# Hybrid mLSTM/HGRN mixer followed by a top-4 routed expert layer

A Trainium2 kernel in Tile, and a series of changes to it. Each change is traced through the code, then its result is given.

The front part normalises and projects the tokens, runs the mLSTM and HGRN mixers, adds their output to `x2` and routes each of the 256 tokens to four of 32 experts. The expert loop then runs e from 0 to 32: `dispatch` gathers up to 64 tokens per expert for a pair of experts, `expert` runs the two weight stages as a generator that the loop advances step by step, and `combine` adds the gated `YP` rows of finished pairs to `x2`. Weights stream through tiles of 16 KiB per partition that `slot()` takes in rotation from four ring pools, while PSUM holds the tags `pu`, `pt` and `pd` with one buffer each and `pm` with three. `finale` applies the last RMS norm and stores `out`; a `tc.If` body handles tokens beyond an expert's 64 slots and then stores again. The scheduler orders all engines by the recorded reads and writes of tiles and by the release of tile slots.

## The inputs

The reference program's inputs, by name, type and shape:

~~~text
x: float32 [1, 256, 1024]
c: float32 [1, 1024]
ctx: float32 [1, 256, 1024]
c_ctx: float32 [1024]
w_ada: float32 [1, 1024, 6144]
b_ada: float32 [1, 6144]
norm1_g: float32 [1, 1024]
w_in: float32 [1, 1024, 4112]
mlstm_conv: float32 [1, 3, 3, 512]
mlstm_gate_b: float32 [1, 4, 4]
mlstm_norm_g: float32 [1, 512]
hgrn_conv: float32 [1, 3, 3, 1024]
hgrn_f_b: float32 [1, 2, 512]
hgrn_lb_raw: float32 [1, 512]
hgrn_norm_g: float32 [1, 512]
w_out: float32 [1, 1024, 1024]
norm2_g: float32 [1, 1024]
router_w: float32 [1, 1024, 32]
router_b: float32 [1, 32]
w_gu: float32 [1, 32, 1024, 2048]
b_gu: float32 [1, 32, 2048]
w_down: float32 [1, 32, 1024, 1024]
b_down: float32 [1, 32, 1024]
final_g: float32 [1024]
~~~

## The kernel

This version passes the check below. Parts that the changes do not touch are left out, as marked.

~~~python
from contextlib import ExitStack
import numpy as np
import concourse.bass as bass
import concourse.tile as tile
from concourse import mybir
from concourse._compat import with_exitstack
FT = mybir.dt.float32
FR = mybir.dt.float32r
BF = mybir.dt.bfloat16
I32 = mybir.dt.int32
U8 = mybir.dt.uint8
AF = mybir.ActivationFunctionType
OP = mybir.AluOpType
AX = mybir.AxisListType
EPS = 1e-6
D = 1024
T = 256
NE = 32
CAP = 64
NR, NR2, NR3, NR4 = 3, 3, 2, 1
SP = 3
@with_exitstack
def tile_hybrid_backbone(
    ctx: ExitStack, tc: tile.TileContext,
    x, c, cx, c_ctx, w_ada, b_ada, norm1_g, w_in, ml_conv, ml_gate_b, ml_norm_g,
    hg_conv, hg_f_b, hg_lb, hg_norm_g, w_out, norm2_g, router_w, router_b,
    w_gu, b_gu, w_down, b_down, final_g, out,
):
    nc = tc.nc
# ... lines 30 to 32 left out
    PSUM = bass.MemoryType.PSUM
    def bcast(src, n):
        return bass.AP(tensor=src.tensor, offset=src.offset, ap=[[0, 128], [1, n]])
    consts = ctx.enter_context(tc.tile_pool(name="consts", bufs=1))
    ring = ctx.enter_context(tc.tile_pool(name="ring", bufs=NR))
    keep = ctx.enter_context(tc.tile_pool(name="keep", bufs=1))
    front = ExitStack()
    split = front.enter_context(tc.tile_pool(name="split", bufs=SP))
    fc = front.enter_context(tc.tile_pool(name="fc", bufs=1))
    ident = consts.tile([128, 128], FT)
    jp = fc.tile([128, 128], I32)
    nc.gpsimd.iota(jp, pattern=[[1, 128]], base=0, channel_multiplier=-1)
    dve.tensor_scalar(ident, jp, 0.0, None, op0=OP.is_equal)
    ones = fc.tile([128, 128], FT)
    dve.memset(ones, 1.0)
    one_c = consts.tile([128, 1], FT)
    dve.memset(one_c, 1.0)
    tri = fc.tile([128, 128], FT)
    dve.tensor_scalar(tri, jp, 0.0, None, op0=OP.is_gt)
    islot = consts.tile([128, CAP], FT)
    nc.gpsimd.iota(islot, pattern=[[1, CAP]], base=0, channel_multiplier=0,
                   allow_small_or_imprecise_dtypes=True)
    gate = keep.tile([128, 2, NE], FT)
    posm = keep.tile([128, 2, NE], FT)
    bgT = keep.tile([128, NE * 16], FT)
    cnt_i = keep.tile([1, NE + 1], I32)
    evac_i = [0]
    def evac(o, i):
        evac_i[0] += 1
        if evac_i[0] % 4:
            act(o, i, AF.Copy)
        else:
            dve.tensor_copy(o, i)
    ahead = 100
    def halves(src, behind=()):
        wh = split.tile([128, 1024], FR, name="wh")
        wl = split.tile([128, 1024], FR, name="wl")
        with tc.high_priority(min(ahead, tc.cur_priority)), ExitStack() as st_:
            for i in behind:
                st_.enter_context(tc.issue_after(i.ins))
            act(wh, src, AF.Copy)
            dve.tensor_sub(wl, src, wh.bitcast(FT))
        return wh, wl
    def rsqrt(o, ssq, n, pool, tiles=None):
        v, w, t = tiles or [pool.tile(list(o.shape), FT, name=f"rs{i}", bufs=2) for i in range(3)]
        dve.tensor_scalar(v, ssq, 1.0 / n, EPS, op0=OP.mult, op1=OP.add)
        dve.tensor_scalar(t.bitcast(I32), v.bitcast(I32), 1, None, op0=OP.logical_shift_right)
        dve.tensor_scalar(w, v, -0.5, None, op0=OP.mult)
        dve.tensor_scalar(o.bitcast(I32), t.bitcast(I32), -1.0, float(0x5F3759DF), op0=OP.mult, op1=OP.add)
        for _ in range(3):
            if o.shape[-1] == 1 and len(o.shape) == 2:
                dve.scalar_tensor_tensor(t, o, w, o, op0=OP.mult, op1=OP.mult)
            else:
                dve.tensor_mul(t, o, o)
                dve.tensor_mul(t, t, w)
            dve.scalar_tensor_tensor(o, t, 1.5, o, op0=OP.add, op1=OP.mult)
    rings = [(ring, NR)]
    loaded = [0]
    def slot():
        pools = [p for p, n in rings for _ in range(n)]
        loaded[0] += 1
        return pools[(loaded[0] - 1) % len(pools)].tile([128, 4096], FT, name="w")
    def load_blocks(w, r0, n, c0):
        v = slot().rearrange("p (a f) -> p a f", a=n)
        nc.sync.dma_start(v, w[r0:r0 + 128 * n, c0:c0 + 4096 // n].rearrange("(a p) f -> p a f", p=128))
        return v
    def load_rows(w, r0, n, parts=1):
        v = slot().rearrange("p (a f) -> p a f", a=n)
        src = w[r0:r0 + 128 * n, :].rearrange("(p a) f -> p a f", a=n)
        for i in range(parts):
            q = slice(i * n // parts, (i + 1) * n // parts)
            nc.sync.dma_start(v[:, q], src[:, q])
        return v
    def load_in(*c0):
        v = slot().rearrange("p (j a f) -> p j a f", j=2, a=8)
        for j in range(2):
            nc.sync.dma_start(v[:, j], w_in[0, :, c0[j]:c0[j] + 256].rearrange("(a p) f -> p a f", p=128))
        return v[:, 0], v[:, 1]
    sel = fc.tile([128, 2, NE], FT, name="sel")
    pj = front.enter_context(tc.tile_pool(name="pj", bufs=4, space=PSUM))
    ms = front.enter_context(tc.tile_pool(name="ms", bufs=1, space=PSUM))
    def bank(one=False):
        return ms.tile([128, 512], FT, name="t", bufs=1) if one else ms.tile([128, 512], FT, name="m", bufs=3)
    fo = front.enter_context(tc.tile_pool(name="fo", bufs=1))
    n2r = fo.tile([128, 512], FT, name="n2r")
    add1 = fo.tile([128, 1], FT, name="add1")
    shc = fo.tile([128, 8], FT, name="shc")
    dr = ctx.enter_context(tc.tile_pool(name="dr", bufs=1, space=bass.MemoryType.DRAM))
    scr = dr.tile([2, 2 * D], FT, name="scr")
    hss = fo.tile([128, 2, 8], FT, name="hss")
    hr = fo.tile([128, 2, 8], FT, name="hr")
    R = 36
    right_m = ExitStack()
    fm = right_m.enter_context(tc.tile_pool(name="fm", bufs=1, side="right"))
    yh = fm.tile([128, 2, 512], FT, name="yh")
    mk = fm.tile([128, 2, 512], FT, name="mk")
    mq = fm.tile([128, 2, 256], FT, name="mq")
    bcol = fm.tile([128, 9, R], FT, name="bcol")
    NM = fm.tile([R, 256], FT, name="NM")
    mv = fm.tile([128, 4, 4, 130], FT, name="mv")
    right = ExitStack()
    ph = right.enter_context(tc.tile_pool(name="ph", bufs=1, side="right"))
    hh = ph.tile([128, 8, 512], FR, name="hh")
    hl = ph.tile([128, 8, 512], FR, name="hl")
    front_x = ExitStack()
    px = front_x.enter_context(tc.tile_pool(name="px", bufs=1, side="right"))
    stc = px.tile([16, 128], FT, name="stc")
    nc.scalar.dma_start(stc[0:8], c[0].rearrange("(b p) -> b p", p=128))
    nc.scalar.dma_start(stc[8:16], c_ctx.rearrange("(b p) -> b p", p=128))
    xin = px.tile([128, 4, D], FT, name="xin")
    for a in (2, 3, 0, 1):
        nc.sync.dma_start(xin[:, a], (x[0] if a > 1 else cx[0])[128 * (a % 2):128 * (a % 2) + 128])
    st = px.tile([128, 2, 128], FT, name="st")
    nc.gpsimd.memset(st, 0.0)
    r = 0
    col = {}
    def stage(name, src, j=0):
        nonlocal r
        n = src.shape[0]
        nc.gpsimd.dma_start(st[r:r + n, j, :], src)
        col[name] = r
        r += n
# ... lines 155 to 163 left out
    gb = fc.tile([128, 1], FT, name="gb")
# ... lines 165 to 167 left out
    wgp = px.tile([128, 8, 32], FT, name="wgp")
# ... lines 169 to 174 left out
    ptr = bank()
    nc.tensor.transpose(ptr[:, 0:16], stc, ident[0:16, 0:16])
    silc = fc.tile([128, 16], FT, name="silc")
    act(silc, ptr[:, 0:16], AF.Sigmoid)
    silr = fc.tile([128, 8, 32], FT, name="silr")
    nc.gpsimd.memset(silr, 0.0)
    dve.tensor_mul(silr[:, :, 0:2], silc.rearrange("p (w k) -> p k w", w=2), ptr[:, 0:16].rearrange("p (w k) -> p k w", w=2))
    ss = fc.tile([128, 4], FT, name="ss")
    r1 = fc.tile([128, 4], FT, name="r1")
    hT = px.tile([128, 8, 512], FT, name="hT")
    for g in (1, 0):
        for a in (2 * g, 2 * g + 1):
            act(hT[:, 2 * a:2 * a + 2].rearrange("p k t -> p (k t)"), xin[:, a], AF.Square, accum_out=ss[:, a:a + 1])
        rsqrt(r1[:, 2 * g:2 * g + 2], ss[:, 2 * g:2 * g + 2], D, fc)
        for a in (2 * g, 2 * g + 1):
            dve.tensor_scalar(xin[:, a], xin[:, a], r1[:, a:a + 1], None, op0=OP.mult)
    for k in range(8):
        pb = bank()
        for a in range(4):
            nc.tensor.transpose(pb[:, a * 128:(a + 1) * 128], xin[:, a, k * 128:(k + 1) * 128], ident)
        (act(hT[:, k, :], pb, AF.Copy) if k % 2 else dve.tensor_copy(hT[:, k, :], pb))
    ptr = bank()
    nc.tensor.transpose(ptr[:, 0:128], st[:, 0, :], ident)
    nc.tensor.transpose(ptr[:, 128:256], st[:, 1, :], ident)
    cols = fc.tile([128, 256], FT, name="cols")
    dve.tensor_copy(cols, ptr[:, :256])
    hc0 = 128 + col["hc"]
    sel16 = px.tile([128, 16], FT, name="sel16")
    dve.tensor_reduce(sel16, ident.rearrange("p (j r) -> p r j", r=32)[:, 0:16], axis=AX.X, op=OP.add)
    sel4 = px.tile([128, 128], FT, name="sel4")
    nc.gpsimd.memset(sel4, 0.0)
    dve.tensor_copy(sel4.rearrange("p (g r) -> p g r", g=4)[:, :, 0:4], sel16.rearrange("p (g h) -> p g h", g=4))
    def gemv(gp, qs):
        pa = pj.tile([128, 512], FT, name="pj")
        for q in qs:
            w = load_blocks(w_ada[0], 256 * q, 2, 2 * D * gp)
            for i in range(2):
                for j in range(4):
                    mm(pa[32 * j:32 * j + 32, :], silr[:, 2 * q + i], w[:, i, j * 512:(j + 1) * 512],
                       start=(q == qs[0] and i == 0), stop=(q == qs[-1] and i == 1))
        return pa
    def columns(p_, row):
        for i in range(4):
            nc.tensor.transpose(p_[:, i * 128:(i + 1) * 128], row[:, i * 128:(i + 1) * 128], ident)
        return p_.rearrange("p (c j r) -> p j c r", c=4, j=4)
    pa = gemv(0, range(4))
    arow = px.tile([128, 512], FT, name="arow")
    arow_ = act(arow, pa, AF.Copy)
    mod = fc.tile([128, 16, 2], FT, name="mod")
# ... lines 224 to 226 left out
    gain = fc.tile([128, 8, 2], FT, name="gain")
# ... lines 228 to 230 left out
    def quarter(w, i):
        return w[:, 4 * i:4 * i + 4, :].rearrange("p a f -> p (a f)")
    last_p = [None]
    def proj_cols(w, t0s, parts=None):
        ps = [pj.tile([128, 512], FT, name="pj") for _ in t0s]
# ... lines 236 to 246 left out
    def proj_tok(w, tiles):
        ps = [pj.tile([128, 512], FT, name="pj") for _ in range(len(tiles) // 2)]
# ... lines 249 to 260 left out
    def conv_silu(ps, t0, taps, dst=None, scale=1.0):
        pre = fw.tile([128, 512], FT, name="pre")
        ac = fw.tile([128, 512], FT, name="ac")
# ... lines 264 to 284 left out
    def queued(ins):
        return tc.issue_after(ins[-1].ins)
# ... lines 287 to 300 left out
    lbw = fc.tile([128, 4], FT, name="lbw")
    lb0 = fc.tile([128, 4], FT, name="lb0")
    lb1 = fc.tile([128, 4], FT, name="lb1")
# ... lines 304 to 310 left out
    sx = px.tile([128, 128], I32, name="sx")
    nc.gpsimd.iota(sx, pattern=[[1, 128]], base=0, channel_multiplier=0)
    sy = px.tile([128, 128], I32, name="sy")
    nc.gpsimd.iota(sy, pattern=[[0, 128]], base=0, channel_multiplier=1)
    dve.tensor_tensor(sx, sx, sy, op=OP.bitwise_xor)
    lmask = fc.tile([128, 7, 128], U8, name="lmask")
# ... lines 317 to 324 left out
    gq = px.tile([128, 512], FT, name="gq")
# ... lines 326 to 329 left out
    def rev(ap):
        return ap.rearrange("p (a t) -> p a t", a=2)[:, :, ::-1]
    fs = ExitStack()
    cp = fs.enter_context(tc.tile_pool(name="cp", bufs=1, reuse_waits="tile"))
    fw = fs.enter_context(tc.tile_pool(name="fw", bufs=2, reuse_waits="tile"))
    nc.gpsimd.memset(mv[:, :, :, 128:130], 1.0)
    big = cp.tile([128, 4, 2, 256], FT, name="hsT").rearrange("p a h t -> p (a h) t")
    WW = cp.tile([128, 4, 512], FT, name="WW")
    ig, fg, t0_, blk = [big[0:R, 2 * i:2 * i + 2].rearrange("p a t -> p (a t)") for i in range(4)]
    F_ = fw.tile([128, 512], FT, name="kl")[0:R]
    u_ = WW[0:R, 3]
    BB = WW[0:R, 0:3].rearrange("p a t -> p (a t)")[:, 0:1152].rearrange("p (a t) -> p a t", t=128)
    MM = cp.tile([128, 2, 258], FT, name="sc")
# ... lines 343 to 358 left out
    umax = fc.tile([R, 4], FT, name="umax")
    dve.tensor_reduce(umax, u_.rearrange("p (b t) -> p b t", b=4), axis=AX.X, op=OP.max)
    gtot = fc.tile([R, 4], FT, name="gtot")
    dve.tensor_copy(gtot, F_[:, 127:512:128])
    mst = fc.tile([R, 4], FT, name="mst")
# ... lines 364 to 371 left out
    gs = fc.tile([R, 8], FT, name="gs")
# ... lines 373 to 393 left out
    def hgrn_inputs(hp, wf, first=None):
        fgt = cp.tile([128, 2, 2, 512], FT, name="fgt", bufs=2)
        hq = cp.tile([128, 2, 256], FT, name="hq", bufs=2)
        hv = cp.tile([128, 4, 256], FT, name="hv", bufs=2)
# ... lines 398 to 418 left out
    def hgrn_scan(hp, fgt, hq, hv):
        hsT = cp.tile([128, 4, 2, 256], FT, name="hsT")
        WW = cp.tile([128, 4, 512], FT, name="WW")
        K0 = fw.tile([128, 512], FT, name="kl")
# ... lines 423 to 431 left out
        def four(p):
            return p.rearrange("p (h a t) -> p h a t", h=2, a=2)
# ... lines 434 to 441 left out
        while m <= 128:
            bi = 128 // m
            if m <= 64:
                kl = fw.tile([128, 512], FT, name="kl")
                ql = fw.tile([128, 512], FT, name="ql")
# ... lines 447 to 468 left out
            def part(j, i):
                if m == 1:
                    return WW[:, j:j + 2].rearrange("p d (h b i) -> p d h b i", h=2, i=2)[:, :, :, :, i]
                return WW[:, j:j + 2].rearrange("p d (b i j) -> p d b i j", i=2, j=m)[:, :, :, i]
            def tot(i):
                if m == 1:
                    return Tm[:, :, :, i::2]
                return Tm[:, :, i::2].unsqueeze(3).to_broadcast([128, 2, 2 * bi, m])
# ... lines 477 to 486 left out
            if m < 128:
                tn = fw.tile([128, 2, 2 * bi], FT, name=f"tn{m}", bufs=1)
# ... lines 489 to 496 left out
        sc = cp.tile([128, 2, 258], FT, name="sc")
# ... lines 498 to 524 left out
    def rows(gp, half):
        if half == 0:
            ars[gp] = t = fo.tile([128, 512], FT, name="ar")
# ... lines 528 to 537 left out
    def mlstm_qk():
        m0 = col["mc"]
        w = load_in(0, 256)
        for b in range(4):
            if b % 2 == 0:
                ps = proj_cols(w[b // 2], (256, 256) if b == 0 else (0, 0))
            taps = lambda t, b=b: cols[:, m0 + 4 * t + b:m0 + 4 * t + b + 1]
            if b < 2:
                conv_silu(ps[b % 2], 256, taps, mq[:, b], scale=64 ** -0.5)
            else:
                conv_silu(ps[b % 2], 0, taps, mk[:, b - 2])
    def mlstm_v():
        w = load_in(512, 768)
        for i in range(2):
            ps = proj_tok(w[i], (0, 1, 2, 3))
            for j in range(2):
                act(mv[:, 2 * j:2 * j + 2, 2 * i:2 * i + 2, 0:128], ps[j].rearrange("p a (h d) -> p a h d", h=2), AF.Copy)
    def out_gate(c0, f0, silu):
        w = load_in(c0, c0 + 256)
        for i in range(2):
            ps = proj_tok(w[i], (2, 3))[0]
            o = og[:, :, f0 + 256 * i:f0 + 256 * i + 256]
            if silu:
                act(o, ps, AF.Sigmoid)
                dve.tensor_mul(o, o, ps)
            else:
                act(o, ps, AF.Copy)
# ... lines 565 to 574 left out
    ep = front.enter_context(tc.tile_pool(name="ep", bufs=1, reuse_waits="tile"))
    hT2 = ep.tile([128, 2, 8, 128], FT, name="hT2")
    bgs = ep.tile([128, 512], FT, name="bgs")
    sh2 = ep.tile([128, D], FT, name="sh2")
    nc.gpsimd.dma_start(sh2, bcast(scr[0, D:2 * D], D))
    rw = ep.tile([128, 8, NE], FT, name="rw")
    nc.gpsimd.dma_start(rw, router_w[0].rearrange("(a p) e -> p a e", p=128))
    rb = ep.tile([128, NE], FT, name="rb")
    nc.gpsimd.dma_start(rb, bcast(router_b, NE))
    lg = ep.tile([128, 2, NE], FT, name="lg")
    top = ep.tile([128, 2, 8], FT, name="top")
    eq = ep.tile([128, 2, NE], FT, name="eq")
    ce = ep.tile([128, 2, NE], FT, name="ce")
    cg = ep.tile([128, 2], FT, name="cg")
    nm = ep.tile([128, 2], FT, name="nm")
    gsum = ep.tile([128, 2], FT, name="gsum")
    mx = ep.tile([1, 1], FT, name="mx")
    rst = [[ep.tile([128, 1], FT, name=f"rt{i}", bufs=2) for i in range(3)] for _ in range(2)]
    mixed = ExitStack()
    ey = mixed.enter_context(tc.tile_pool(name="ey", bufs=1, reuse_waits="tile"))
    ym = ey.tile([128, 2, 512], FT, name="ym")
    yTh = ey.tile([128, 4, T], FR, name="yTh")
    yTl = ey.tile([128, 4, T], FR, name="yTl")
    og = ey.tile([128, 2, D], FT, name="og")
    def normed(a, hs):
        yy = ym if hs[0] == 0 else yh
        sqj = ey.tile([128, 128], FT, name="sqj")
        for h in hs:
            act(sqj, yy[:, a, (h % 4) * 128:(h % 4 + 1) * 128], AF.Square, accum_out=hss[:, a, h:h + 1])
        rsqrt(hr[:, a, hs[0]:hs[-1] + 1], hss[:, a, hs[0]:hs[-1] + 1], 128, ey)
        for h in hs:
            s = slice((h % 4) * 128, (h % 4 + 1) * 128)
            dve.scalar_tensor_tensor(yy[:, a, s], yy[:, a, s], hr[:, a, h:h + 1], og[:, a, h * 128:(h + 1) * 128], op0=OP.mult, op1=OP.mult)
    fp = fs.enter_context(tc.tile_pool(name="dp", bufs=1, reuse_waits="tile"))
    idb = fp.tile([128, 128], BF, name="idb")
    dve.tensor_copy(idb, ident)
    mneg = fp.tile([128, 2, 4, 128], BF, name="mneg")
# ... lines 612 to 614 left out
    msT = fp.tile([128, 4, 4, 256], FT, name="msT")
# ... lines 616 to 625 left out
    def mlstm(tau):
        for d_ in range(2):
            B = 2 + (tau if d_ == 0 else 1 - tau)
# ... lines 629 to 637 left out
            AT = {}
            for b, (kt, ci) in enumerate(keys_):
                pn = pns[b == B]
                for hp in range(2):
                    E_ = fp.tile([128, 2, 128], FT, name="E_", bufs=11)
# ... lines 643 to 647 left out
            for hp in range(2):
# ... lines 649 to 653 left out
                dn = fp.tile([128, 2], FT, name="dn", bufs=2)
# ... lines 655 to 665 left out
    def halved(k, s, ps, name):
        g = cols[:, 128 + col[name] + k:128 + col[name] + k + 1]
        act(yTh[:, k, s], ps, AF.Copy, scale=g)
        dve.scalar_tensor_tensor(yTl[:, k, s], ps, g, yTh[:, k, s].bitcast(FT), op0=OP.mult, op1=OP.subtract)
    def through(a, k, wh, wl, n, start=False):
        s, f = slice(a * 128, (a + 1) * 128), slice(n * 512, (n + 1) * 512)
        mm(po_[a][n], yTh[:, k, s], wh[:, f], start=start, stop=False)
        mm(po_[a][n], yTh[:, k, s], wl[:, f], start=False, stop=False)
        mm(po_[a][n], yTl[:, k, s], wh[:, f], start=False, stop=False)
    def gated(a):
        normed(a, range(4))
        p_ = bank(True)
        for k in range(4):
            nc.tensor.transpose(p_[:, k * 128:(k + 1) * 128], ym[:, a, k * 128:(k + 1) * 128], ident)
        for k in range(3):
            halved(k, slice(a * 128, (a + 1) * 128), p_[:, k * 128:(k + 1) * 128], "mg")
        act(hT2[:, a, 3], p_[:, 384:512], AF.Copy, scale=cols[:, 128 + col["mg"] + 3:128 + col["mg"] + 4])
    def project(a):
        for n in range(2):
            f = slice(n * 512, (n + 1) * 512)
            for k in range(3):
                through(a, k, *wo[k], n)
            last_e[0] = mm(po_[a][n], hT2[:, a, 3], wo[3][:, f], start=False, stop=True)
            dve.tensor_mul(h2[:, a, f], po_[a][n], g1b[:, f])
            dve.tensor_add(x2[:, a, f], x2[:, a, f], h2[:, a, f])
            dve.tensor_mul(h2[:, a, f], x2[:, a, f], sc2[:, f])
            act(po_[a][n], x2[:, a, f], AF.Square, accum_out=ss[:, 2 * n + a:2 * n + a + 1])
    def finish(a):
        for k in range(0, 8, 4):
            p_ = bank()
            for i in range(4):
                nc.tensor.transpose(p_[:, i * 128:(i + 1) * 128], h2[:, a, (k + i) * 128:(k + i + 1) * 128], ident)
            act(hT2[:, a, k:k + 4], p_.rearrange("p (i t) -> p i t", i=4), AF.Copy)
        dve.tensor_add(ss[:, a:a + 1], ss[:, a:a + 1], ss[:, 2 + a:3 + a])
        rsqrt(r1[:, a:a + 1], ss[:, a:a + 1], D, None, rst[a])
        pl = bank()
        for k in range(8):
# ... lines 703 to 705 left out
        dve.max(top[:, a], lg[:, a])
        dve.tensor_scalar(sel[:, a], lg[:, a], v4, None, op0=OP.is_gt)
        dve.tensor_reduce(cg[:, a:a + 1], sel[:, a], axis=AX.X, op=OP.add)
        dve.tensor_scalar(cg[:, a:a + 1], cg[:, a:a + 1], -1.0, 4.0, op0=OP.mult, op1=OP.add)
        dve.tensor_scalar(eq[:, a], lg[:, a], v4, None, op0=OP.is_equal)
        dve.tensor_tensor_scan(ce[:, a], eq[:, a], eq[:, a], 0.0, op0=OP.add, op1=OP.bypass)
        dve.scalar_tensor_tensor(eq[:, a], ce[:, a], cg[:, a:a + 1], eq[:, a], op0=OP.is_le, op1=OP.mult)
        dve.tensor_add(sel[:, a], sel[:, a], eq[:, a])
        dve.tensor_scalar(nm[:, a:a + 1], top[:, a, 0:1], -1.0, None, op0=OP.mult)
        act(gate[:, a], lg[:, a], AF.Exp, bias=nm[:, a:a + 1])
        dve.scalar_tensor_tensor(gate[:, a], gate[:, a], 1.0, sel[:, a], op0=OP.mult, op1=OP.mult,
                                 accum_out=gsum[:, a:a + 1])
        dve.reciprocal(gsum[:, a:a + 1], gsum[:, a:a + 1])
        dve.tensor_scalar(gate[:, a], gate[:, a], gsum[:, a:a + 1], None, op0=OP.mult)
    def norm2(a):
        for n in range(2):
            f = slice(n * 512, (n + 1) * 512)
            if a == 0:
                nc.gpsimd.tensor_scalar(h2[:, a, f], h2[:, a, f], r1[:, a:a + 1], None, op0=OP.mult)
                nc.gpsimd.tensor_add(h2[:, a, f], h2[:, a, f], sh2[:, f])
            else:
                dve.scalar_tensor_tensor(h2[:, a, f], h2[:, a, f], r1[:, a:a + 1], sh2[:, f], op0=OP.mult, op1=OP.add)
    out_gate(3600, 512, True)
    rows(2, 1)
    for a in range(2):
        normed(a, range(4, 8))
    for k in range(0, 4, 2):
        p_ = pj.tile([128, 512], FT, name="pj")
        for i in range(2):
            for a in range(2):
                nc.tensor.transpose(p_[:, (2 * i + a) * 128:(2 * i + a + 1) * 128],
                                    yh[:, a, (k + i) * 128:(k + i + 1) * 128], ident)
        for i in range(2):
            halved(k + i, slice(0, T), p_[:, 256 * i:256 * i + 256], "hg")
    mlstm(0)
    mlstm(1)
    out_gate(1024, 0, False)
    p_ = bank(True)
    for k in range(8):
        mm(p_[:, 0:NE], shc[:, k:k + 1].to_broadcast([128, 128]), rw[:, k], start=(k == 0), stop=(k == 7))
# ... lines 746 to 751 left out
    po_ = [[pj.tile([128, 512], FT, name="pj") for _ in range(2)] for _ in range(2)]
# ... lines 753 to 761 left out
    lp = mixed.enter_context(tc.tile_pool(name="lp", bufs=1, reuse_waits="tile"))
    g1b, sc2 = [lp.tile([128, D], FT, name=f"row{i}") for i in range(2)]
# ... lines 764 to 766 left out
    keep2 = ctx.enter_context(tc.tile_pool(name="keep2", bufs=1, side="right", reuse_waits="tile"))
    x2 = keep2.tile([128, 2, D], FT)
    h2 = keep2.tile([128, 2, D], FT)
    g2b = keep2.tile([128, D], FT)
    nc.gpsimd.dma_start(x2, x[0].rearrange("(a p) d -> p a d", p=128))
    nc.gpsimd.dma_start(g2b, bcast(scr[1, D:2 * D], D))
    nc.gpsimd.dma_start(bgs, b_gu[0].rearrange("e (b f) -> (e b) f", f=512))
    rings.append((ctx.enter_context(tc.tile_pool(name="ring2", bufs=NR2, side="right", reuse_waits="tile")), NR2))
# ... lines 775 to 781 left out
    rings.append((ctx.enter_context(tc.tile_pool(name="ring3", bufs=NR3, side="right", reuse_waits="tile")), NR3))
    norm2(0)
    p_ = bank(True)
    for i in range(4):
        nc.tensor.transpose(p_[:, i * 128:(i + 1) * 128], bgs[:, i::4], ident)
    act(bgT.rearrange("p (r i) -> p i r", i=4), p_.rearrange("p (i r) -> p i r", i=4), AF.Copy)
    finish(1)
    norm2(1)
    p_ = bank()
    mm(p_[:, 0:NE], tri, sel[:, 0], start=True, stop=True)
    mm(p_[:, NE:2 * NE], ones, sel[:, 0], start=True, stop=False)
    mm(p_[:, NE:2 * NE], tri, sel[:, 1], start=False, stop=True)
    dve.scalar_tensor_tensor(posm.rearrange("p a e -> p (a e)"), p_[:, 0:2 * NE], 1.0,
                             sel.rearrange("p a e -> p (a e)"), op0=OP.add, op1=OP.mult)
    dve.tensor_scalar(posm, posm, -1.0, None, op0=OP.add)
    q_ = bank(True)
    mm(q_[:, 0:NE], ones, sel[:, 0], start=True, stop=False)
    mm(q_[:, 0:NE], ones, sel[:, 1], start=False, stop=True)
    dve.tensor_copy(cnt_i[:, 0:NE], q_[0:1, 0:NE])
    dve.tensor_reduce(mx, q_[0:1, 0:NE], axis=AX.X, op=OP.max)
# ... lines 802 to 804 left out
    rings.append((back.enter_context(tc.tile_pool(name="ring4", bufs=NR4, reuse_waits="tile")), NR4))
    eb = back.enter_context(tc.tile_pool(name="eb", bufs=2, reuse_waits="tile"))
    e1 = back.enter_context(tc.tile_pool(name="e1", bufs=1, reuse_waits="tile"))
    pu = back.enter_context(tc.tile_pool(name="pu", bufs=1, reuse_waits="tile", space=PSUM))
    pm = back.enter_context(tc.tile_pool(name="pm", bufs=3, reuse_waits="tile", space=PSUM))
    def ebank():
        return pm.tile([128, 512], FT, name="pm")
    def dispatch(pos_of, gate_of, nj, eng=nc.gpsimd):
        S = e1.tile([128, 2, 2, CAP], FT, name="S")
        G = e1.tile([128, 2, 2, CAP], FT, name="G")
        ns = nj * CAP
        for a in range(2):
            for j in range(nj):
                eng.tensor_scalar(S[:, a, j], islot, pos_of(a, j), None, op0=OP.is_equal)
        for a in range(2):
            for j in range(nj):
                nc.gpsimd.tensor_scalar(G[:, a, j], islot, pos_of(a, j), gate_of(a, j), op0=OP.is_equal, op1=OP.mult)
        XT = eb.tile([128, 8, 2 * CAP], FT, name="XT", bufs=2)
        hv = h2.rearrange("p a (q m i) -> p a q i m", q=4, i=2)
        for k in range(0, 8, 4):
            p_ = ebank()
            for i in range(4):
                for a in range(2):
                    mm(p_[:, i * ns:(i + 1) * ns], hv[:, a, (k + i) // 2, i % 2],
                       S[:, a, 0:nj].rearrange("p j s -> p (j s)"), start=(a == 0), stop=(a == 1))
            act(XT[:, k:k + 4, 0:ns], p_[:, 0:4 * ns].rearrange("p (i s) -> p i s", i=4), AF.Copy)
        GT = eb.tile([128, T], FT, name="GT", bufs=3)
        p_ = ebank()
        for a in range(2):
            nc.tensor.transpose(p_[0:ns, a * 128:(a + 1) * 128], G[:, a, 0:nj].rearrange("p j s -> p (j s)"), ident)
        act(GT[0:ns], p_[0:ns, :T], AF.Copy)
        return XT, GT
    def expert(wg_, wd_, XT, bias, yp, parts=1):
        ps = pu.tile([128, 1024], FT, name="pu")
        for k in range(8):
            w = w if k % 2 else load_rows(wg_, k * 128, 2)
            for n in range(2):
                for j in range(2):
# ... lines 843 to 845 left out
        s = e1.tile([128, 1024], FT, name="gu")
        for n in range(2):
            f = slice(n * 512, (n + 1) * 512)
            evac(s[:, f], ps[:, f])
        pt = pu.tile([128, 1024], FT, name="pt")
        sv = s.rearrange("p (q m i) -> p q i m", q=2, i=4)
        for f in range(8):
            nc.tensor.transpose(pt[:, f * 128:(f + 1) * 128], sv[:, f // 4, f % 4], ident)
        pv = pt.rearrange("p (f j s) -> p f j s", j=2, s=CAP)
        def bc(i):
            return bias[:, 8 * i:8 * i + 8].unsqueeze(2).to_broadcast([128, 8, CAP])
        gl = e1.tile([128, 8, CAP], FT, name="gl")
        dve.tensor_tensor(gl, pv[:, :, 0], bc(0), op=OP.add)
        dve.tensor_scalar(gl, gl, 7.0, None, op0=OP.min)
        sg = e1.tile([128, 8, CAP], FT, name="sg")
        act(sg, gl, AF.Sigmoid, scale=1.702)
        ln = e1.tile([128, 8, CAP], FT, name="ln")
        dve.tensor_tensor(ln, pv[:, :, 1], bc(1), op=OP.add)
        dve.tensor_scalar(ln, ln, 7.0, -7.0, op0=OP.min, op1=OP.max)
        dve.tensor_mul(gl, gl, sg)
        aT = eb.tile([128, 8, CAP], FT, name="aT")
        dve.scalar_tensor_tensor(aT, ln, 1.0, gl, op0=OP.add, op1=OP.mult)
        yield
        pd_ = pu.tile([128, 512], FT, name="pd")
        for q in range(2):
            w = load_rows(wd_, q * 512, 4, parts if q else 1)
            for i in range(4):
                k = 4 * q + i
                for n in range(2):
                    mm(pd_[64 * n:64 * n + 64, :], aT[:, k], w[:, i, n * 512:(n + 1) * 512], start=(k == 0), stop=(k == 7))
        for n in range(2):
            f = slice(n * 512, (n + 1) * 512)
            dve.tensor_mul(yp[:, f], pd_[64 * n:64 * n + 64, :], g2b[64 * n:64 * n + 64, f])
        yield
    def combine(GTs, YP, np_, ns=128):
        for a in range(2):
            for n in range(2):
                p_ = ebank()
                for j in range(np_):
                    mm(p_, GTs[j][0:ns, a * 128:(a + 1) * 128], YP[0:ns, j, n * 512:(n + 1) * 512],
                       start=(j == 0), stop=(j == np_ - 1))
                f = slice(n * 512, (n + 1) * 512)
                dve.tensor_add(x2[:, a, f], x2[:, a, f], p_)
    def biases():
        bt = ring.tile([128, 4096], FT, name="w")
        bd, gatT = bt[0:NE, 0:D], bt[0:NE, D:D + T]
        nc.sync.dma_start(bd, b_down[0])
        p_ = ebank()
        for a in range(2):
            nc.tensor.transpose(p_[0:NE, a * 128:(a + 1) * 128], gate[:, a], ident)
        act(gatT, p_[0:NE, 0:T], AF.Copy)
        for a in range(2):
            for n in range(2):
                p_ = ebank()
                f = slice(n * 512, (n + 1) * 512)
                mm(p_, gatT[:, a * 128:(a + 1) * 128], bd[:, f], start=True, stop=True)
                t = e1.tile([128, 512], FT, name="ct")
                dve.tensor_mul(t, p_, g2b[:, f])
                dve.tensor_add(x2[:, a, f], x2[:, a, f], t)
    XTs, GTs, YPs = {}, {}, {}
    jobs = {}
    def start(e):
        p = e // 2
        if e % 2 == 0:
            XTs[p], GTs[p] = dispatch(lambda a, i: posm[:, a, e + i:e + i + 1],
                                      lambda a, i: gate[:, a, e + i:e + i + 1], 2, nc.gpsimd if e else dve)
        if e % 4 == 0:
            YPs[e // 4] = eb.tile([128, 2, D], FT, name="YP", bufs=1)
        XT, c = XTs[p], CAP * (e % 2)
        jobs[e] = expert(w_gu[0, e], w_down[0, e], lambda k: XT[:, k, c:c + CAP],
                         bgT[:, 16 * e:16 * e + 16], YPs[e // 4][64 * (e % 2):64 * (e % 2) + 64, p % 2],
                         4 if e == NE - 1 else 1)
    for e in range(NE + 1):
        if e < NE:
            start(e)
            next(jobs[e])
        if e > 0:
            next(jobs[e - 1])
            if e == 7:
                biases()
            if e % 4 == 0 and e < NE:
                p = e // 2 - 2
                combine([GTs[p], GTs[p + 1]], YPs[p // 2], 2)
            elif e % 2 == 0 and e >= NE - 2:
                p = e // 2 - 1
                combine([GTs[p]], YPs[p // 2][:, p % 2:p % 2 + 1], 1)
        if e < NE:
            next(jobs[e])
    s2 = e1.tile([128, 4], FT, name="s2")
    rr2 = e1.tile([128, 2], FT, name="rr2")
    def finale():
        fgt = ring.tile([128, 4096], FT, name="w")
        fg_b = fgt[:, 0:D]
        nc.sync.dma_start(fg_b, bass.AP(tensor=final_g.tensor, offset=final_g.offset, ap=[[0, 128], [1, D]]))
        junk, res = fgt[:, D:2 * D], fgt[:, 2 * D:].rearrange("p (a f) -> p a f", a=2)
        for a in range(2):
            for n in range(2):
                f = slice(n * 512, (n + 1) * 512)
                act(junk[:, f], x2[:, a, f], AF.Square, accum_out=s2[:, 2 * a + n:2 * a + n + 1])
                nc.gpsimd.tensor_mul(res[:, a, f], x2[:, a, f], fg_b[:, f])
            dve.tensor_add(s2[:, 2 * a:2 * a + 1], s2[:, 2 * a:2 * a + 1], s2[:, 2 * a + 1:2 * a + 2])
            rsqrt(rr2[:, a:a + 1], s2[:, 2 * a:2 * a + 1], D, e1)
            dve.tensor_scalar(res[:, a, 0:512], res[:, a, 0:512], rr2[:, a:a + 1], None, op0=OP.mult)
            nc.sync.dma_start(out[0, a * 128:(a + 1) * 128, 0:512], res[:, a, 0:512])
            act(res[:, a, 512:], res[:, a, 512:], AF.Copy, scale=rr2[:, a:a + 1])
            nc.scalar.dma_start(out[0, a * 128:(a + 1) * 128, 512:], res[:, a, 512:])
    finale()
    most = nc.values_load(cnt_i[0:1, NE:NE + 1], min_val=0, max_val=T)
    with tc.If(most > CAP):
        with tc.For_i(0, NE, 1) as e:
            n_e = nc.values_load(cnt_i[0:1, bass.ds(e, 1)], min_val=0, max_val=T)
            for ch in range(1, T // CAP):
                with tc.If(n_e > ch * CAP):
                    pe = e1.tile([128, 2, 2], FT, name="pe")
                    be = e1.tile([128, 16], FT, name="be")
                    dve.tensor_scalar(pe[:, 0], posm[:, :, bass.ds(e, 1)].rearrange("p a o -> p (a o)"),
                                      float(-ch * CAP), None, op0=OP.add)
                    dve.tensor_copy(pe[:, 1], gate[:, :, bass.ds(e, 1)].rearrange("p a o -> p (a o)"))
                    dve.tensor_copy(be, bgT.rearrange("p (e b) -> p e b", b=16)[:, bass.ds(e, 1), :].rearrange("p o b -> p (o b)"))
                    XT, GT = dispatch(lambda a, i: pe[:, 0, a:a + 1], lambda a, i: pe[:, 1, a:a + 1], 1)
                    YP = eb.tile([128, 2, D], FT, name="YP", bufs=1)
                    for _ in expert(w_gu[0][bass.ds(e, 1)].rearrange("o k f -> (o k) f"),
                                    w_down[0][bass.ds(e, 1)].rearrange("o k f -> (o k) f"),
                                    lambda k: XT[:, k, 0:CAP], be, YP[0:64, 0]):
                        pass
                    combine([GT], YP, 1, 64)
        finale()
    back.close()
def kernel(x, c, ctx, c_ctx, w_ada, b_ada, norm1_g, w_in, mlstm_conv, mlstm_gate_b, mlstm_norm_g,
           hgrn_conv, hgrn_f_b, hgrn_lb_raw, hgrn_norm_g, w_out, norm2_g, router_w, router_b,
           w_gu, b_gu, w_down, b_down, final_g):
    import concourse.bacc as _bacc
    import concourse.tile as _tile
    from concourse.bass_utils import run_bass_kernel_spmd
    arrays = {"x": x, "c": c, "ctx": ctx, "c_ctx": c_ctx, "w_ada": w_ada, "b_ada": b_ada, "norm1_g": norm1_g,
              "w_in": w_in, "mlstm_conv": mlstm_conv, "mlstm_gate_b": mlstm_gate_b, "mlstm_norm_g": mlstm_norm_g,
              "hgrn_conv": hgrn_conv, "hgrn_f_b": hgrn_f_b, "hgrn_lb_raw": hgrn_lb_raw, "hgrn_norm_g": hgrn_norm_g,
              "w_out": w_out, "norm2_g": norm2_g, "router_w": router_w, "router_b": router_b, "w_gu": w_gu,
              "b_gu": b_gu, "w_down": w_down, "b_down": b_down, "final_g": final_g}
    arrays = {k: np.ascontiguousarray(v) for k, v in arrays.items()}
    nc = _bacc.Bacc("TRN2", target_bir_lowering=False, num_devices=1)
    ins = {k: nc.dram_tensor(f"{k}_dram", v.shape, mybir.dt.from_np(v.dtype), kind="ExternalInput").ap()
           for k, v in arrays.items()}
    o = nc.dram_tensor("out_0_dram", x.shape, FT, kind="ExternalOutput").ap()
    with _tile.TileContext(nc, schedule_with_timeline_sim=True) as tc:
        tile_hybrid_backbone(tc, *ins.values(), o)
    nc.finalize()
    r = run_bass_kernel_spmd(nc, [{f"{k}_dram": v for k, v in arrays.items()}], core_ids=[0])
    return np.asarray(r.results[0]["out_0_dram"])
~~~

## The check

Each version is built for the chip and then run in the instruction-level simulator with its race detector on. The run must end, and the outputs must be finite and agree with the reference within bounds. A version can fail by a data race (a PSUM bank conflict among them), a semaphore race, a deadlock, NaN or inf, wrong values, a read of memory that it has not written, or a refusal by the build. The simulator fills memory that was never written with NaN and refuses most reads of bytes that still belong to an earlier tile. Tile gives a tile its slot at its first write; tiles of one tag take their slots in the order in which the code first writes them, while other ready work may be reordered; a deadlock over slots is found when the kernel is built.

## Change 1, to the kernel above

~~~diff
--- before.py
+++ after.py
@@ -866,7 +866,7 @@
         aT = eb.tile([128, 8, CAP], FT, name="aT")
         dve.scalar_tensor_tensor(aT, ln, 1.0, gl, op0=OP.add, op1=OP.mult)
         yield
-        pd_ = pu.tile([128, 512], FT, name="pd")
+        pd_ = pu.tile([128, 1024], FT, name="pu")[:, 0:512] if parts > 1 else pu.tile([128, 512], FT, name="pd")
         for q in range(2):
             w = load_rows(wd_, q * 512, 4, parts if q else 1)
             for i in range(4):
@@ -926,30 +926,48 @@
             if e % 4 == 0 and e < NE:
                 p = e // 2 - 2
                 combine([GTs[p], GTs[p + 1]], YPs[p // 2], 2)
-            elif e % 2 == 0 and e >= NE - 2:
+            elif e == NE - 2:
                 p = e // 2 - 1
                 combine([GTs[p]], YPs[p // 2][:, p % 2:p % 2 + 1], 1)
         if e < NE:
             next(jobs[e])
     s2 = e1.tile([128, 4], FT, name="s2")
     rr2 = e1.tile([128, 2], FT, name="rr2")
-    def finale():
+    last_GT, last_YP = GTs[NE // 2 - 1], YPs[NE // 4 - 1][:, 1:2]
+    def finale(parts, squares):
         fgt = ring.tile([128, 4096], FT, name="w")
         fg_b = fgt[:, 0:D]
         nc.sync.dma_start(fg_b, bass.AP(tensor=final_g.tensor, offset=final_g.offset, ap=[[0, 128], [1, D]]))
-        junk, res = fgt[:, D:2 * D], fgt[:, 2 * D:].rearrange("p (a f) -> p a f", a=2)
+        res = fgt[:, 2 * D:].rearrange("p (a f) -> p a f", a=2)
+        for n in range(2):
+            for a in range(2):
+                squares(a, n, fgt[:, D + 512 * a:D + 512 * a + 512])
         for a in range(2):
+            dve.tensor_add(s2[:, 2 * a:2 * a + 1], s2[:, 2 * a:2 * a + 1], s2[:, 2 * a + 1:2 * a + 2])
+            rsqrt(rr2[:, a:a + 1], s2[:, 2 * a:2 * a + 1], D, e1)
             for n in range(2):
                 f = slice(n * 512, (n + 1) * 512)
-                act(junk[:, f], x2[:, a, f], AF.Square, accum_out=s2[:, 2 * a + n:2 * a + n + 1])
-                nc.gpsimd.tensor_mul(res[:, a, f], x2[:, a, f], fg_b[:, f])
-            dve.tensor_add(s2[:, 2 * a:2 * a + 1], s2[:, 2 * a:2 * a + 1], s2[:, 2 * a + 1:2 * a + 2])
-            rsqrt(rr2[:, a:a + 1], s2[:, 2 * a:2 * a + 1], D, e1)
-            dve.tensor_scalar(res[:, a, 0:512], res[:, a, 0:512], rr2[:, a:a + 1], None, op0=OP.mult)
-            nc.sync.dma_start(out[0, a * 128:(a + 1) * 128, 0:512], res[:, a, 0:512])
-            act(res[:, a, 512:], res[:, a, 512:], AF.Copy, scale=rr2[:, a:a + 1])
-            nc.scalar.dma_start(out[0, a * 128:(a + 1) * 128, 512:], res[:, a, 512:])
-    finale()
+                dve.scalar_tensor_tensor(res[:, a, f], parts(a, f), rr2[:, a:a + 1], fg_b[:, f], op0=OP.mult, op1=OP.mult)
+                (nc.scalar if n else nc.sync).dma_start(out[0, a * 128:(a + 1) * 128, f], res[:, a, f])
+    xs = [pu.tile([128, 1024], FT, name="pt"), [ebank(), ebank()]]
+    def last(a, f):
+        return xs[0][:, f] if a == 0 else xs[1][f.start // 512]
+    for n in range(2):
+        for a in range(2):
+            f = slice(n * 512, (n + 1) * 512)
+            mm(last(a, f), ident, x2[:, a, f], start=True, stop=False)
+    for n in range(2):
+        for a in range(2):
+            f = slice(n * 512, (n + 1) * 512)
+            mm(last(a, f), last_GT[:, a * 128:(a + 1) * 128], last_YP[:, 0, f], start=False, stop=True)
+    def squares(a, n, junk):
+        f = slice(n * 512, (n + 1) * 512)
+        act(junk, last(a, f), AF.Square, accum_out=s2[:, 2 * a + n:2 * a + n + 1])
+    finale(last, squares)
+    for a in range(2):
+        for n in range(2):
+            f = slice(n * 512, (n + 1) * 512)
+            act(x2[:, a, f], last(a, f), AF.Copy)
     most = nc.values_load(cnt_i[0:1, NE:NE + 1], min_val=0, max_val=T)
     with tc.If(most > CAP):
         with tc.For_i(0, NE, 1) as e:
@@ -969,7 +987,8 @@
                                     lambda k: XT[:, k, 0:CAP], be, YP[0:64, 0]):
                         pass
                     combine([GT], YP, 1, 64)
-        finale()
+        finale(lambda a, f: x2[:, a, f],
+               lambda a, n, junk: act(junk, x2[:, a, n * 512:(n + 1) * 512], AF.Square, accum_out=s2[:, 2 * a + n:2 * a + n + 1]))
     back.close()
 def kernel(x, c, ctx, c_ctx, w_ada, b_ada, norm1_g, w_in, mlstm_conv, mlstm_gate_b, mlstm_norm_g,
            hgrn_conv, hgrn_f_b, hgrn_lb_raw, hgrn_norm_g, w_out, norm2_g, router_w, router_b,
~~~

The last expert pair is no longer combined into x2; `ident` and `last_GT` matmuls sum it in PSUM, a reworked `finale` reads that sum, it is then copied back to x2, and the last expert's `pd_` takes tag `pu`. Two things are to be checked: whether each accumulation group in `xs` has a bank to itself, and whether x2 holds the full sum before the `tc.If` body reads it.

`xs` holds one `pt` tile of 1024 fp32 columns and two `ebank()` tiles of 512. A bank holds 512 fp32 per partition, so `xs[0][:, f]` is one of the two banks of `pt`, and `xs[1]` is two banks of tag `pm`. Four `start=True` matmuls precede four `start=False` ones, and a starting matmul clears written-bits only in its own bank (the Trainium skill, PSUM — Partial Sum Buffer). Four groups in four banks cannot disturb each other.

In the loop, e = 4, 8, ..., 28 add pairs 0 to 13 to x2 and e = 30 adds pair 14. At e = 32 neither branch is taken, so `ident` carries pairs 0 to 14 into the banks, and `last_GT` with `YPs[7][:, 1:2]` adds pair 15 once.

`act(x2[:, a, f], last(a, f), AF.Copy)` then writes the full sum to x2 ahead of `tc.If`, and the body's reads of x2 wait for those four writes. The copies are the last readers of `xs`, and the matmuls are the last readers of `last_GT` and `last_YP`, so the body finds its slots free.

Verdict: it passes the check.

Result: the version passed the check.

## Change 2, on top of change 1

~~~diff
--- before.py
+++ after.py
@@ -948,7 +948,7 @@
             for n in range(2):
                 f = slice(n * 512, (n + 1) * 512)
                 dve.scalar_tensor_tensor(res[:, a, f], parts(a, f), rr2[:, a:a + 1], fg_b[:, f], op0=OP.mult, op1=OP.mult)
-                (nc.scalar if n else nc.sync).dma_start(out[0, a * 128:(a + 1) * 128, f], res[:, a, f])
+                nc.sync.dma_start(out[0, a * 128:(a + 1) * 128, f], res[:, a, f])
     xs = [pu.tile([128, 1024], FT, name="pt"), [ebank(), ebank()]]
     def last(a, f):
         return xs[0][:, f] if a == 0 else xs[1][f.start // 512]
~~~

In `finale`, the stores of both column halves of `res` to `out` are issued from `nc.sync`, where the second half was issued from `nc.scalar`. Two things are to be checked: whether each store waits for the `scalar_tensor_tensor` that writes its half of `res`, and whether the stores of the second `finale` land in `out` after those of the first.

Each pass of the inner loop in `finale` writes `res[:, a, f]` with `dve.scalar_tensor_tensor`, and the `nc.sync.dma_start` on the next line reads the same 512 columns. That is a read after a write on one tile, so the scheduler makes each store wait for VectorE, whichever queue issues it. Four stores of 128 rows by 512 columns cover `out` once.

Both `finale` calls store to the same four rectangles. One queue does not order their bytes, since DMAs through one engine may finish their writes out of order (the Trainium skill, DMA: Bandwidth & Descriptors). Each is a write after a write on `out`, so the scheduler makes the later stores wait for the earlier ones. The first four stores read `fgt`, so its `ring` slot is released when they have completed.

The `tc.For_i` body calls `expert` three times with six `slot()` tiles each. These 18 tiles rotate over nine entries, three of them `ring`, which puts six tiles on its three slots. The loop block starts only with those slots free, and the second `finale` follows it. Its stores come after the first four have landed.

Verdict: it passes the check.

Result: the version passed the check.

## Change 3, to the kernel above

~~~diff
--- before.py
+++ after.py
@@ -17,7 +17,8 @@
 T = 256
 NE = 32
 CAP = 64
-NR, NR2, NR3, NR4 = 3, 3, 2, 1
+NR = 3
+NR2, NR3, NR4, NR5 = 2, 1, 2, 1
 SP = 3
 @with_exitstack
 def tile_hybrid_backbone(
@@ -43,7 +44,7 @@
     jp = fc.tile([128, 128], I32)
     nc.gpsimd.iota(jp, pattern=[[1, 128]], base=0, channel_multiplier=-1)
     dve.tensor_scalar(ident, jp, 0.0, None, op0=OP.is_equal)
-    ones = fc.tile([128, 128], FT)
+    ones = consts.tile([128, 128], FT)
     dve.memset(ones, 1.0)
     one_c = consts.tile([128, 1], FT)
     dve.memset(one_c, 1.0)
~~~

The ring pools are resized through NR2, NR3 and NR4 to two, one and two buffers, a constant NR5 is added, and `ones` moves from pool `fc` to `consts`. Two things are to be checked: whether `ring4` with two buffers fits in the SBUF left beside `eb` and `e1`, and whether the slots that `slot()` rotates over suffice for all weight tiles held at once.

`ring4` opens together with `eb`, `e1`, `pu` and `pm`. `pj` and `ms` take 4 + 4 PSUM banks, and `pu` and `pm` take 5 + 3 of the same eight, so `front` and its SBUF pools are closed by then. A weight tile is 16 KiB per partition, and 3 + 2 + 1 + 2 of them take 128 KiB. `keep2` adds 20, `eb` 8 + 3 + 4 + 8 = 23, `e1` about 14, and `keep` and `consts` about 4, the 512 bytes of `ones` included. The sum of 189 KiB is under the 208 KiB usable (the Trainium skill, SBUF — State Buffer).

Each `rings.append` carries the constant that its pool has as `bufs`, so `slot()` rotates over eight entries that match eight slots. In `expert`, each `load_rows` rebinds `w` after the matmuls for k and k + 1, or for one q, have used the old tile. The matmuls need one weight tile at a time. A load that waits for a slot waits for matmuls that stand earlier in the code, so no circle forms and eight slots suffice.

Verdict: it passes the check.

Result: the version passed the check.

## Change 4, on top of change 2

~~~diff
--- before.py
+++ after.py
@@ -866,7 +866,7 @@
         aT = eb.tile([128, 8, CAP], FT, name="aT")
         dve.scalar_tensor_tensor(aT, ln, 1.0, gl, op0=OP.add, op1=OP.mult)
         yield
-        pd_ = pu.tile([128, 1024], FT, name="pu")[:, 0:512] if parts > 1 else pu.tile([128, 512], FT, name="pd")
+        pd_ = pu.tile([128, 512], FT, name="pd")
         for q in range(2):
             w = load_rows(wd_, q * 512, 4, parts if q else 1)
             for i in range(4):
~~~

The last expert's `pd_` is again a tile of tag `pd`, as for every other expert, and no longer a slice of a `pu` tile. Two things are to be checked: whether the tags `pu`, `pt` and `pd` together with the three `pm` buffers fit in PSUM's eight banks, and whether the last expert's matmuls into `pd_` wait until the previous expert's products have been read.

Tiles of tags `pu` and `pt` have 1024 fp32 columns, 4 KiB per partition or two banks each, and `pd` has 512 columns, one bank. Pool `pu` has `bufs=1`, and `pm` has three tiles of one bank. The total is 2 + 2 + 1 + 3 = 8 banks, exactly what a partition has, and `xs` draws on tags `pt` and `pm`, which are already counted.

At e = 31, `next(jobs[e - 1])` runs the last step of expert 30: sixteen matmuls fill its `pd_`, and two `dve.tensor_mul` read partitions 0-63 and 64-127 into `yp`. At e = 32 the same call runs expert 31, whose `pd_` is the next tile of the one `pd` slot. The slot is released when both products have been read, so the matmul with k = 0, n = 0 waits for them. They need `g2b`, expert 30's own matmuls and the slot of `YPs[7]`, which the products of expert 28 have already taken, so nothing waits in a circle.

Inside the bank, n = 0 and n = 1 write different quadrants. `start=(k == 0)` clears written-bits on the written quadrants alone, so both groups keep their sums.

Verdict: it passes the check.

Result: the version passed the check.

## Change 5, on top of change 2

~~~diff
--- before.py
+++ after.py
@@ -926,7 +926,7 @@
             if e % 4 == 0 and e < NE:
                 p = e // 2 - 2
                 combine([GTs[p], GTs[p + 1]], YPs[p // 2], 2)
-            elif e == NE - 2:
+            elif e % 2 == 0 and e >= NE - 2:
                 p = e // 2 - 1
                 combine([GTs[p]], YPs[p // 2][:, p % 2:p % 2 + 1], 1)
         if e < NE:
~~~

The condition on the single-pair `combine` is widened from e equal to NE - 2 to every even e at or above NE - 2. Two things are to be checked: whether the `ebank` tiles of `combine` are released in time for the two in `xs`, and whether each expert pair enters the sum that `finale` reads exactly once.

`combine` takes one `ebank()` tile per (a, n), four in turn from the three `pm` slots, and each is last read by its `dve.tensor_add` into x2. The two `ebank()` tiles of `xs` follow them in the code. The adds need only their own matmuls and x2, so the slots come free and this place holds.

In the loop, e = 4, 8, ..., 28 add pairs 0 to 13 and e = 30 adds pair 14. At e = 32 the first branch fails on `e < NE`, and the widened test accepts 32 with p = 15. `combine` therefore adds `GTs[15]` with `YPs[7][:, 1:2]` to x2.

`last_GT` is `GTs[NE // 2 - 1]`, which is `GTs[15]`, and `last_YP` is `YPs[7][:, 1:2]`, the same operands. After the loop, `ident` loads x2, now holding pairs 0 to 15, into the four banks, and the `start=False` matmuls add pair 15 a second time. `finale` squares, scales and stores that sum. Every token held by expert 30 or 31 gets that contribution twice, and the stored values are wrong.

Verdict: it gives wrong values.

Result: the version gave wrong values.

~~~text
output 0 (1, 256, 1024): relative error 5.784e-02 (under 2e-2 is asked for); farthest at (0, 10, 577): -84.45970916748047 for -44.35453414916992
~~~
